# Forward pass of a mixed-attention transformer stack over 256 tokens

A Trainium2 kernel in Tile, and a series of changes to it. Each change is traced through the code, then its result is given.

The 256 tokens are handled as two token tiles of 128 rows, each driven by Python generators that yield the tag of the next weight unit; `merge` runs an attention generator beside a projection. Weights arrive by DMA in the `wr` ring and are split by ScalarE and VectorE into a high and a low part in the `w` ring, and `mm3` multiplies them with three matmuls. PSUM is divided by tag for each token tile: one `mm` bank, one `tr` bank and two `a` banks, which makes eight banks for both. Attention writes scores to `a`, `softmax` moves them to `se` tiles in SBUF, `pTs` transposes them through `tr`, and value matmuls collect into another `a` tile. The framework generates the semaphores from the tile accesses, and a tile takes its slot at its first write.

## The inputs

The reference program's inputs, by name, type and shape:

~~~text
x: float32 [1, 256, 1024]
ffn1_norm: float32 [1, 1024]
ffn1_w_gu: float32 [1, 1024, 5504]
ffn1_w_down: float32 [1, 2752, 1024]
mix_norm: float32 [1, 1024]
w_in: float32 [1, 1024, 3352]
cmp_pos_k: float32 [1, 32, 64]
cmp_pos_v: float32 [1, 32, 64]
cmp_k_w1: float32 [1, 2048, 256]
cmp_k_w2: float32 [1, 256, 64]
cmp_v_w1: float32 [1, 2048, 256]
cmp_v_w2: float32 [1, 256, 64]
hgrn_lower_bound: float32 [1, 512]
hgrn_out_norm: float32 [1, 128]
w_out: float32 [1, 1024, 1024]
ffn2_norm: float32 [1, 1024]
ffn2_w_gu: float32 [1, 1024, 5504]
ffn2_w_down: float32 [1, 2752, 1024]
final_norm: float32 [1024]
p_2: float32 [2, 1, 256, 256]
ffn1_w_in_2: float32 [2, 1024, 5632]
ffn1_w_out_2: float32 [2, 2816, 1024]
ffn2_w_in_2: float32 [2, 1024, 5632]
ffn2_w_out_2: float32 [2, 2816, 1024]
ln_g_2: float32 [2, 4, 1024]
ln_b_2: float32 [2, 4, 1024]
ple_w_gate_2: float32 [2, 1024, 1024]
ple_b_gate_2: float32 [2, 1024]
ple_w_proj_2: float32 [2, 256, 1024]
fox_w_in_2: float32 [1, 1024, 3088]
fox_b_f_2: float32 [1, 16]
fox_w_o_2: float32 [1, 1024, 1024]
mla_w_dq_2: float32 [1, 1024, 384]
mla_q_norm_2: float32 [1, 384]
mla_w_uq_2: float32 [1, 384, 16, 192]
mla_w_o_2: float32 [1, 2048, 1024]
kv_w_down_2: float32 [1024, 320]
kv_norm_2: float32 [256]
kv_w_up_2: float32 [256, 16, 256]
~~~

## The kernel

This version passes the check below. Parts that the changes do not touch are left out, as marked.

~~~python
import math
from collections import deque
import numpy as np
import concourse.bacc as bacc
import concourse.bass as bass
import concourse.tile as tile
from concourse import mybir
from concourse.bass_utils import run_bass_kernel_spmd
FT = mybir.dt.float32
FR = mybir.dt.float32r
U8 = mybir.dt.uint8
AF = mybir.ActivationFunctionType
OP = mybir.AluOpType
PSUM = bass.MemoryType.PSUM
D = 1024
S = 256
P = 128
F1 = 2752
F2 = 2816
ALPHA = 4.0 ** 0.25
NEG = -1e30
HEADS = [0, 4, 1, 5, 2, 6, 3, 7]
FV = [0, 5, 10, 16]
LEVELS = [2, 4, 8, 16, 32, 64]
AHEAD = 2
N_WR = 6
N_S2 = 20
N_W = 42
N_SE = 8
HP = 100
HALF = 512
W_WO = 4
W_FO = 0
W_PG = 0
LAG0 = 1
RAMP = 8
PRE = 1
L_F1 = 5
L_F2 = 3
L_G1 = 5
L_G2 = 4
L_PL = 5
L_KD = 5
L_FX = 3
L_FO = 4
L_WO = 3
L_MO = 6
L_ML = 5
# ... lines 49 to 51 left out
    def up(c):
        f0 = 256 * c
        fw = min(256, F - f0)
        cols = [(f0, f0 + fw), (F + f0, F + f0 + fw)]
        return [(tag + "u", "s", [(wg, P * k, P * k + P, cols) for k in (2 * j, 2 * j + 1)])
                for j in range(4)]
    def down(c):
        f0 = 256 * c
        fw = min(256, F - f0)
        return [(tag + "d", "s", [(wd, f0 + r, min(f0 + r + P, F), [(0, D)])])
                for r in range(0, fw, P)]
# ... lines 63 to 66 left out
def col_units(tag, w, cols, K, per):
    ks = list(range(K // P))
    return [(tag, "s", [(w, P * k, P * k + P, cols) for k in ks[i:i + per]])
            for i in range(0, len(ks), per)]
def out_units(tag, w, rows, wide):
    out = [(tag, "s", [(w, r0, r1, [(0, D)])]) for r0, r1 in rows[:wide]]
    rest = rows[wide:]
    for c in (0, 512):
        out += [(tag, "s", [(w, r0, r1, [(c, c + 512)]) for r0, r1 in rest[i:i + 2]])
                for i in range(0, len(rest), 2)]
    return out
def row_blocks(n):
    return [(P * i, P * i + P) for i in range(n)]
def head_cols(base, heads, w, stride=None, off=0):
    return [(base + (stride or w) * h + off, base + (stride or w) * h + off + w) for h in heads]
def plan(a):
    un = ffn_units("f1", a["ffn1_w_gu"][0], a["ffn1_w_down"][0], F1)
    w = a["w_in"][0]
    gl = [(1280 + 3 * h + b, 1280 + 3 * h + b + 1) for b in range(3) for h in HEADS]
    un += col_units("hf", w, [(1816, 2328)], D, 2)
    un += col_units("hq", w, [(1304, 1816)], D, 2)
# ... lines 88 to 100 left out
    for l in range(2):
# ... lines 102 to 106 left out
            def fv(i):
                cols = [(2048 + 64 * FV[i], 2048 + 64 * FV[i + 1])]
                return col_units("fv", w, [(3072, 3088)] * (i == 0) + cols, D, 2)
# ... lines 110 to 114 left out
        else:
            uq = a["mla_w_uq_2"][0].reshape(384, 16 * 192)
            up = a["kv_w_up_2"].reshape(256, 16 * 256)
            def kv(g):
                hs = range(4 * g, 4 * g + 4)
                return (col_units("mk", up, head_cols(0, hs, 128, 256), 256, 2)
                        + col_units("mv", up, head_cols(0, hs, 128, 256, 128), 256, 2))
            def q(g):
                return col_units("mq", uq, head_cols(0, range(4 * g, 4 * g + 4), 128, 192), 384, 2)
            def qr(g):
                return col_units("qr", uq, head_cols(0, range(8 * g, 8 * g + 8), 64, 192, 128), 384, 2)
            un += kv(0) + col_units("dq", a["mla_w_dq_2"][0], [(0, 384)], D, 2)
# ... lines 127 to 133 left out
def slice_shape(sl):
    w, r0, r1, cols = sl
    return (P if r1 is None else r1 - r0), sum(c1 - c0 for c0, c1 in cols)
def unit_halves(slices):
    out, full = [], HALF
    for i, sl in enumerate(slices):
        w = slice_shape(sl)[1]
        for c0 in range(0, w, HALF):
            n = min(HALF, w - c0)
            if full + n > HALF:
                out.append([])
                full = 0
            out[-1].append((i, c0, c0 + n, full))
            full += n
    return out, [h[-1][3] + h[-1][2] - h[-1][1] for h in out]
# ... lines 149 to 164 left out
def constants():
# ... lines 166 to 185 left out
    c["base"] = (r[:, None] // 2 == r[None, :] // 2) & (r[:, None] <= r[None, :])
    c["fsel"] = (r[:, None] == np.arange(16)[None, :]) | (r[:, None] == 32 + np.arange(16)[None, :])
    inv = np.float32(10000.0) ** (-np.arange(32, dtype=np.float32) * np.float32(2.0 / 64))
    ang = (np.arange(S, dtype=np.float32)[:, None] * inv[None, :]).astype(np.float32)
# ... lines 190 to 204 left out
def merge(main, side, per=1):
    ret = None
    try:
        tag = next(main)
        while True:
            u = yield tag
            tag = main.send(u)
# ... lines 212 to 218 left out
def urgent(f):
    def g(self, *a, **k):
        with self.tc.high_priority(offset=HP):
            return f(self, *a, **k)
    return g
class Net:
    def __init__(self, nc, tc, sb, ps, a, units, offs):
        self.nc, self.tc, self.sb, self.ps, self.a = nc, tc, sb, ps, a
        self.units, self.offs = units, offs
        self.c = {}
        self.nw = 0
        self.live = deque()
        self.sh = {}
        self.uid = 0
    def t(self, tag, shape, bufs, dt=FT):
        self.uid += 1
        return self.sb.tile(shape, dt, name=f"{tag}_{self.uid}", tag=tag, bufs=bufs)
    def s2(self, cols=512, dt=FT):
        return self.t("s2", [P, cols], N_S2, dt)
    def wt(self, dt=FT):
        return self.t("w", [P, HALF], N_W, dt)
    def keep(self, w, n, dt=FT):
        return self.t("keep", [P, n, w], 5, dt)
    def col(self, n=1):
        return self.t("col", [P, n], 26)
    def pt(self, tag, cols=512):
        self.uid += 1
        return self.ps.tile([P, cols], FT, name=f"{tag}{self.T}_{self.uid}", tag=f"{tag}{self.T}",
                            bufs={"mm": 1, "tr": 1, "a": 2}[tag])
    def load_unit(self, n):
        nc = self.nc
        tag, kind, slices = self.units[n]
        out = [[] for _ in slices]
        o = self.offs[n]
        todo = []
        for h, w in zip(*unit_halves(slices)):
            src = self.a["wp"][o:o + P * w].rearrange("(p w) -> p w", p=P)
            o += P * w
            r = self.wt() if kind == "r" else self.t("wr", [P, HALF], N_WR)
            nc.sync.dma_start(r[:, 0:w], src)
            todo.append((h, w, r))
        for h, w, r in todo:
            if kind == "r":
                hi, lo = r, None
            else:
                hi, lo = self.wt(FR), self.wt(FR)
                nc.scalar.activation(hi[:, 0:w], r[:, 0:w], AF.Copy)
                nc.vector.tensor_tensor(lo[:, 0:w], r[:, 0:w], hi[:, 0:w].bitcast(FT), op=OP.subtract)
            for i, c0, c1, at in h:
                rows = slice_shape(slices[i])[0]
                out[i].append(tuple(None if t is None else t[0:rows, at:at + c1 - c0] for t in (hi, lo)))
        return tag, [p[0] if len(p) == 1 else p for p in out]
    def preload(self, n):
        while self.nw < n:
            self.live.append((self.nw, self.load_unit(self.nw)))
            self.nw += 1
    def get_unit(self, n, tag):
        self.preload(min(n + 1 + AHEAD, len(self.units)))
        for i, u in self.live:
            if i == n:
                assert u[0] == tag, (n, u[0], tag)
                return u[1]
        raise AssertionError((n, tag))
    def drop_units(self, n):
        while self.live and self.live[0][0] < n:
            self.live.popleft()
    def mm3(self, out, x, w, start, stop):
        xh, xl = x
        wh, wl = w
        mm = self.nc.tensor.matmul
        mm(out, xh, wh, start=start, stop=False)
        mm(out, xh, wl, start=False, stop=False)
        mm(out, xl, wh, start=False, stop=stop)
    def split(self, hi, lo, src):
        self.nc.scalar.activation(hi, src, AF.Copy)
        self.nc.vector.tensor_tensor(lo, src, hi.bitcast(FT), op=OP.subtract)
    def tr(self, out, src):
        n = src.shape[0]
        self.nc.tensor.transpose(out, src, self.c["ident"][0:n, 0:n])
    def xt_tiles(self, n=8):
        hi = self.t("xh", [P, n, P], 4, FR)
        lo = self.t("xl", [P, n, P], 4, FR)
        return hi, lo
    @urgent
    def to_xT(self, halves, dst=None, k0=0):
        hi, lo = dst or self.xt_tiles()
        for j, h in enumerate(halves):
            pz = self.pt("mm" if j else "tr")
            for i in range(4):
                self.tr(pz[:, P * i:P * i + P], h[:, P * i:P * i + P])
            k = k0 + 4 * j
            self.split(hi[:, k:k + 4, :], lo[:, k:k + 4, :],
                       pz.rearrange("p (k t) -> p k t", t=P))
        return hi, lo
    def dense(self, tag, xT, n_units, N, nk=8, mid=None, bank="mm"):
# ... lines 314 to 324 left out
        return pz
    def out_proj(self, tag, xTs, n, wide, done, banks=("a", "a")):
        accs = [self.pt(b) for b in banks]
        def mm(j, k, w):
            hi, lo = xTs[k // 8]
            self.mm3(accs[j], (hi[:, k % 8, :], lo[:, k % 8, :]), w, k == 0, k == n - 1)
# ... lines 331 to 343 left out
    def half_proj(self, tag, xTs, acc, ks, start, stop):
        for i in range(0, len(ks), 2):
            u = yield tag
            for k, w in zip(ks[i:i + 2], u):
                hi, lo = xTs[k // 8]
                m = k % 8
                self.mm3(acc, (hi[:, m, :], lo[:, m, :]), w, start and k == ks[0], stop and k == ks[-1])
    def rest_proj(self, tag, xTs, acc, ks, order, done):
        yield from self.half_proj(tag, xTs, acc, ks, False, True)
        done(0, acc)
        acc = self.pt("a")
        yield from self.half_proj(tag, xTs, acc, order, True, True)
        done(1, acc)
    def gain(self, key, use=True):
        if key in self.small:
            return self.small[key]
# ... lines 360 to 371 left out
        return e[0]
    def rstd(self, ms, eps, mul=1.0, extra=None, dst=None):
        r = self.col(ms.shape[1]) if dst is None else dst
        nc = self.nc
        if extra is not None:
            nc.vector.tensor_scalar(r, ms, extra, eps, op0=OP.add, op1=OP.add)
        elif mul == 1.0:
            nc.vector.tensor_scalar(r, ms, eps, None, op0=OP.add)
        else:
            nc.vector.tensor_scalar(r, ms, eps, mul, op0=OP.add, op1=OP.mult)
        n = ms.shape[1]
        nc.gpsimd.tensor_tensor(r, r, self.c["mhalf"][:, 0:n], op=OP.pow)
        return r
# ... lines 385 to 400 left out
    def rms_xT(self, src, key, vs=None):
        gb = self.gain(key)
        hs = [self.s2(), self.s2()]
        self.rms(src, gb, hs, vs=vs)
        return self.to_xT(hs)
    @urgent
    def scaled_xT(self, src, key, vs):
        nc = self.nc
        gb = self.gain(key)
        hs = [self.s2(), self.s2()]
        for j, h in enumerate(hs):
            cs = slice(512 * j, 512 * j + 512)
            nc.vector.tensor_tensor(h, src[:, cs], gb[:, cs], op=OP.mult)
        return self.to_xT(hs), self.scales(vs)
    def scales(self, vs):
        r = self.rstd(vs[0], 1e-6, extra=vs[1])
        sc = self.t("sc", [P, 2], 4)
        self.nc.vector.tensor_scalar(sc[:, 0:1], r, 0.5, None, op0=OP.mult)
        self.nc.vector.tensor_tensor(sc[:, 1:2], r, r, op=OP.mult)
        return sc
# ... lines 421 to 472 left out
    def residual(self, x, c, kind):
        st = {"s": [], "v": []}
        def done(j, acc, in1=None):
            with self.tc.high_priority(offset=HP):
                cs = slice(512 * j, 512 * j + 512)
                s = self.col() if kind == "ln" else None
                self.nc.vector.scalar_tensor_tensor(x[:, cs], acc, c, x[:, cs], op0=OP.mult, op1=OP.add,
                                                    accum_out=s)
                st["s"].append(s)
                self.half_stats(kind, j, x, st)
        return st, done
    def ffn(self, tag, xT, F, done, hook=None, sc=None):
# ... lines 485 to 488 left out
        def up(c):
# ... lines 490 to 493 left out
            t, h = w[:, 0:fw], w[:, 256:256 + fw]
            nc.scalar.activation(t, pz[:, 0:fw], AF.Tanh, scale=0.5 if sc is None else sc[:, 0:1])
            nc.vector.scalar_tensor_tensor(t, t, 1.0, pz[:, 0:fw], op0=OP.add, op1=OP.mult)
            if sc is None:
                nc.vector.tensor_tensor(h, t, pz[:, fw:2 * fw], op=OP.mult)
            else:
# ... lines 500 to 502 left out
        def turn(c):
# ... lines 504 to 506 left out
            tp = self.pt("tr")
            rows = []
            for i, f in enumerate(range(0, fw, P)):
                n = min(P, fw - f)
                rows.append(n)
                self.tr(tp[0:n, P * i:P * i + P], h[:, f:f + n])
            hT = self.s2(dt=FR)
            if rows == [P, P]:
                self.split(hT[:, 0:256], hT[:, 256:512], tp[:, 0:256])
            else:
                for i, n in enumerate(rows):
                    self.split(hT[0:n, P * i:P * i + P], hT[0:n, 256 + P * i:256 + P * i + P],
                               tp[0:n, P * i:P * i + P])
            hts[c] = (hT, rows)
        def down(c):
            if c == 0:
                accs.extend((self.pt("a"), self.pt("a")))
            hT, rows = hts.pop(c)
            ws = []
            for i, n in enumerate(rows):
                (w,) = yield tag + "d"
                ws.append(w)
                if c < nch - 1:
                    part(c, hT, rows, i, w, (0, 1))
            if c == nch - 1:
                for j in range(2):
                    for i, w in enumerate(ws):
                        part(c, hT, rows, i, w, (j,))
                    done(j, accs[j])
        def part(c, hT, rows, i, w, js):
            n = rows[i]
            x = (hT[0:n, P * i:P * i + P], hT[0:n, 256 + P * i:256 + P * i + P])
            for j in js:
                self.mm3(accs[j], x, w[j], c == 0 and i == 0, c == nch - 1 and i == len(rows) - 1)
        yield from up(0)
        for c in range(1, nch):
            yield from up(c)
            if c == 3 and hook:
                yield from hook()
            yield from down(c - 1)
        turn(nch - 1)
        yield from down(nch - 1)
    def softmax(self, s, bias, scale, kn, sm):
        nc = self.nc
        e = self.t("se", [P, S], N_SE)
        nm = self.col()
        nc.vector.tensor_tensor_reduce(e[:, 0:kn], s, bias, scale=-scale, scalar=1e30,
                                       op0=OP.add, op1=OP.min, accum_out=nm)
        nc.scalar.activation(e[:, 0:kn], e[:, 0:kn], AF.Exp, bias=nm, scale=-1.0, accum_out=sm)
        return e
    def pTs(self, es, kn):
        per = min(len(es), 512 // kn)
        out = []
        for b in range(0, len(es), per):
            tp = self.pt("tr")
            for n, e in enumerate(es[b:b + per]):
                for i in range(0, kn, P):
                    self.tr(tp[:, kn * n + i:kn * n + i + P], e[:, i:i + P])
            o = self.t("pT", [P, 512], 2)
            if b % (2 * per):
                self.nc.vector.tensor_copy(o[:, 0:per * kn], tp[:, 0:per * kn])
            else:
                self.nc.scalar.activation(o[:, 0:per * kn], tp[:, 0:per * kn], AF.Copy)
            out += [o[:, kn * n:kn * n + kn] for n in range(per)]
        return out
    def mask(self, name, T):
        m = self.c[name]
        return m[:, P:S] if T == 0 else m
    def mixer1(self, T, xT, done):
        nc, sh, c = self.nc, self.sh, self.c
        kn = P * (T + 1)
        tk = slice(P * T, P * T + P)
        oT = self.xt_tiles()
        pz = yield from self.dense("hf", xT, 4, 512)
# ... lines 581 to 591 left out
        for h in range(4):
            nc.tensor.matmul(bp[:, P * h:P * h + P], logf[:, P * h:P * h + P], c["tri"],
                             start=True, stop=True)
        bT = self.s2()
        nc.scalar.activation(bT, bp, AF.Copy)
# ... lines 597 to 715 left out
        def pair(w):
            return w.rearrange("p (n l) -> p n l", l=2)
# ... lines 718 to 733 left out
            def v(w):
                return w.rearrange("p (n two l) -> p n two l", two=2, l=L)
            def cv(w):
                return w.rearrange("p (n l) -> p n l", l=L)
# ... lines 738 to 769 left out
    def hgrn_out(self, T, xT, hg, oT):
# ... lines 771 to 778 left out
        for h in range(4):
            hs = slice(P * h, P * h + P)
            nc.tensor.matmul(op[:, hs], hg["in"][:, hs], v[:, hs], start=True, stop=T == 0)
            if T == 1:
                nc.tensor.matmul(op[:, hs], hg["x"][:, hs], sh["hv"][:, hs], start=False, stop=True)
        o = self.s2()
        nc.scalar.activation(o, op, AF.Copy)
        junk = self.s2()
        ms = self.col(4)
        for h in range(4):
            hs = slice(P * h, P * h + P)
            nc.scalar.activation(junk[:, hs], op[:, hs], AF.Square, scale=P ** -0.5,
                                 accum_out=ms[:, h:h + 1])
        r = self.rstd(ms, 1e-6, 4.0)
        pz = yield from self.dense("hg", xT, 4, 512)
        def h4(w):
            return w.rearrange("p (h d) -> p h d", h=4)
# ... lines 796 to 798 left out
        nc.vector.scalar_tensor_tensor(s, s, 1.0, pz, op0=OP.add, op1=OP.mult)
        nc.vector.tensor_tensor(h4(s), h4(s), gb[:, 0:P].unsqueeze(1).to_broadcast([P, 4, P]), op=OP.mult)
        nc.vector.tensor_tensor(h4(o), h4(o), r.unsqueeze(2).to_broadcast([P, 4, P]), op=OP.mult)
        nc.vector.tensor_tensor(o, o, s, op=OP.mult)
        self.to_xT([o], oT, 4)
    def nsa_proj(self, T, xT, nsa):
# ... lines 805 to 816 left out
        nqT = self.s2().rearrange("p (i t) -> p i t", i=4)
        nc.vector.tensor_tensor(nqT, tp.rearrange("p (i t) -> p i t", i=4),
                                c["qsc"].unsqueeze(2).to_broadcast([P, 4, P]), op=OP.mult)
        nsa["q"] = nqT
        pz = yield from self.dense("vv", xT, 4, 280)
        nc.scalar.activation(sh["nv"][:, T, :], pz[:, 0:256], AF.Copy)
        gt = self.t("gt", [P, 24], 2)
        nc.scalar.activation(gt, pz[:, 256:280], AF.Tanh, scale=0.5)
        nc.vector.tensor_scalar(gt, gt, 0.5, 0.5, op0=OP.mult, op1=OP.add)
        nsa["g"] = gt
    def nsa_attn(self, T, nsa, oT):
        nc, sh, c = self.nc, self.sh, self.c
        kn = P * (T + 1)
        q, gt = nsa["q"], nsa["g"]
        osum = self.s2()
        def coef(sm, br, half=None):
            n, o = (8, 8 * br) if half is None else (4, 8 * br + 4 * half)
            r = self.col(8)[:, 0:n]
            nc.vector.reciprocal(r, sm)
            nc.vector.tensor_tensor(r, r, gt[:, o:o + n], op=OP.mult)
            return r
        def add(op, r, first=False, half=None):
            h0, n = (0, 8) if half is None else (4 * half, 4)
            dst = osum[:, 64 * h0:64 * (h0 + n)]
            t = dst if first else self.s2()[:, 0:64 * n]
            nc.vector.tensor_tensor(t.rearrange("p (h d) -> p h d", h=n),
                                    op[:, 0:64 * n].rearrange("p (h d) -> p h d", h=n),
                                    r.unsqueeze(2).to_broadcast([P, n, 64]), op=OP.mult)
            if not first:
                nc.vector.tensor_tensor(dst, dst, t, op=OP.add)
        alibi = self.mask("alibi", T)
        for br in range(2):
            for half in range(2):
                sm4 = self.col(4)
                sps = [self.pt("a") for _ in range(2)]
                for ii in range(2):
                    for par, sp in enumerate(sps):
                        rows = slice(64 * par, 64 * par + 64)
                        nc.tensor.matmul(sp[:, 256 * ii:256 * ii + kn], q[rows, 2 * half + ii, :],
                                         sh["nkT"][rows, br, 0:kn], start=True, stop=True)
                es = []
                for ii in range(2):
                    for par, sp in enumerate(sps):
                        hh = 2 * ii + par
                        slope = 2.0 ** -(HEADS[4 * half + hh] + 1)
                        es.append((hh, self.softmax(sp[:, 256 * ii:256 * ii + kn], alibi, slope, kn,
                                                    sm4[:, hh:hh + 1])))
                yield
                op = self.pt("a")
                for j, ((hh, e), pT) in enumerate(zip(es, self.pTs([e for _, e in es], kn))):
                    for kt in range(T + 1):
                        nc.tensor.matmul(op[:, 64 * hh:64 * hh + 64], pT[:, P * kt:P * kt + P],
                                         sh["nv"][:, kt, P * br + 64 * (hh % 2):P * br + 64 * (hh % 2) + 64],
                                         start=kt == 0, stop=kt == T)
                    if j == 1:
                        yield
                add(op, coef(sm4, 1 + br, half), br == 0, half)
                yield
        sp = self.pt("a")
        for i in range(4):
            nc.tensor.matmul(sp[:, 32 * i:32 * i + 32], q[:, i, :],
                             sh["kcb"].rearrange("p g b -> p (g b)"), start=True, stop=True)
        def h8(w):
            return w.rearrange("p (h b) -> p h b", h=8)
        s = self.t("se", [P, S], N_SE)[:, 0:128]
        nc.vector.tensor_tensor(h8(s), h8(sp[:, 0:128]),
                                c["dc"][:, 16 * T:16 * T + 16].unsqueeze(1).to_broadcast([P, 8, 16]),
                                op=OP.add)
        nc.vector.tensor_tensor(h8(s), h8(s), c["slope"].unsqueeze(2).to_broadcast([P, 8, 16]),
                                op=OP.mult)
        mx = self.col(8)
        nc.vector.tensor_reduce(mx, h8(s), axis=mybir.AxisListType.X, op=OP.max)
        nc.vector.tensor_tensor(h8(s), h8(s), mx.unsqueeze(2).to_broadcast([P, 8, 16]), op=OP.subtract)
        nc.scalar.activation(s, s, AF.Exp)
        sm = self.col(8)
        nc.vector.tensor_reduce(sm, h8(s), axis=mybir.AxisListType.X, op=OP.add)
        r = coef(sm, 0)
        if T == 0:
            nc.vector.tensor_scalar(r, r, c["valid"], None, op0=OP.mult)
        yield
        pT, = self.pTs([s], P)
        op = self.pt("a")
        nc.tensor.matmul(op, pT[:, 0:P], sh["vbd"].rearrange("p h d -> p (h d)"), start=True, stop=True)
        add(op, r)
        yield
        self.to_xT([osum], oT, 0)
    def fox(self, T, xT, done):
        nc, sh, c = self.nc, self.sh, self.c
        kn = P * (T + 1)
        tk = slice(P * T, P * T + P)
        oT = self.xt_tiles()
        def val(i, bank="mm"):
            n, o = 64 * (FV[i + 1] - FV[i]), 16 if i == 0 else 0
            pz = yield from self.dense("fv", xT, 4, o + n, bank=bank)
            v = self.s2()
            nc.scalar.activation(v[:, 0:n], pz[:, o:o + n], AF.Copy)
            for h in range(FV[i], FV[i + 1]):
                sh["fv", h, T] = v[:, 64 * (h - FV[i]):64 * (h - FV[i]) + 64]
            return pz
        pz = yield from val(0, "a")
        z, l = self.col(16), self.col(16)
        nc.vector.tensor_tensor(z, pz[:, 0:16], self.bf, op=OP.add)
        nc.scalar.activation(l, z, AF.Abs)
        nc.scalar.activation(l, l, AF.Exp, scale=-1.0)
        v = nc.vector
        y, y2, w = self.col(16), self.col(16), self.col(16)
        v.tensor_scalar(y, l, 2.0, None, op0=OP.add)
        v.reciprocal(y, y)
        v.tensor_tensor(y, y, l, op=OP.mult)
        v.tensor_tensor(y2, y, y, op=OP.mult)
        v.tensor_scalar(w, y2, 1.0 / 17, None, op0=OP.mult)
        for k in range(15, 1, -2):
            v.scalar_tensor_tensor(w, w, 1.0 / k, y2, op0=OP.add, op1=OP.mult)
        v.scalar_tensor_tensor(w, w, 1.0, y, op0=OP.add, op1=OP.mult)
        v.tensor_scalar(l, w, 2.0, None, op0=OP.mult)
        ls = self.t("ls", [P, 16], 2)
        nc.vector.scalar_tensor_tensor(ls, z, 0.0, l, op0=OP.min, op1=OP.subtract)
        cp = self.pt("tr")
        nc.tensor.matmul(cp[:, 0:16], c["tri"], ls, start=True, stop=T == 0)
        if T == 0:
            sh["ls"] = ls
            sh["ncT"] = self.keep(S, 1, FR)[:, 0, :]
        else:
            nc.tensor.matmul(cp[:, 0:16], c["ones"], sh["ls"], start=False, stop=True)
        ncp = self.t("se", [P, S], N_SE)
        nc.gpsimd.memset(ncp[:, 0:P], 0.0)
        for j in (0, 32):
            nc.vector.tensor_scalar(ncp[:, j:j + 16], cp[:, 0:16], -1.0, None, op0=OP.mult)
        tp = self.pt("tr")
        self.tr(tp[:, 0:P], ncp[:, 0:P])
        ncT = sh["ncT"]
        nc.scalar.activation(ncT[:, tk], tp[:, 0:P], AF.Copy)
        nc.vector.tensor_tensor(ncT[32:64, tk], tp[32:64, 0:P], ncT[32:64, tk].bitcast(FT), op=OP.subtract)
        st = {}
        def proj(g):
            pz = yield from self.dense("fqk", xT, 4, 512)
            qk = self.s2()
            nc.scalar.activation(qk, pz, AF.Copy)
            tp = self.pt("tr")
            for i in range(4):
                self.tr(tp[:, P * i:P * i + P], qk[:, P * i:P * i + P])
            qT = self.s2()[:, 0:256].rearrange("p (i t) -> p i t", i=2)
            nc.scalar.activation(qT, tp[:, 0:256].rearrange("p (i t) -> p i t", i=2), AF.Copy, scale=0.125)
            if T == 0:
                sh["fk", g] = self.s2().rearrange("p (i t) -> p i t", i=2)
            nc.vector.tensor_copy(sh["fk", g][:, :, tk], tp[:, 256:512].rearrange("p (i t) -> p i t", i=2))
            st["q", g] = qT
            if g in (1, 2):
                yield from val(g)
        def attn(g):
            caus = self.mask("caus", T)
            q, k = st["q", g], sh["fk", g]
            if g % 2 == 0:
                st["on"] = self.s2()
            on = st["on"][:, 256 * (g % 2):256 * (g % 2) + 256]
            sm4 = self.col(4)
            es = []
            sps = [self.pt("a") for _ in range(2)]
            for par, sp in enumerate(sps):
                for p in range(2):
                    h = 4 * g + 2 * p + par
                    nc.tensor.matmul(sp[:, 256 * p:256 * p + kn], self.fsel[:, h:h + 1].to_broadcast([P, P]),
                                     sh["ncT"][:, 0:kn], start=p == 0, stop=False)
            for p in range(2):
                for par, sp in enumerate(sps):
                    rows = slice(64 * par, 64 * par + 64)
                    nc.tensor.matmul(sp[:, 256 * p:256 * p + kn], q[rows, p, :], k[rows, p, 0:kn],
                                     start=False, stop=p == 1)
            for p in range(2):
                for par, sp in enumerate(sps):
                    hh = 2 * p + par
                    es.append((hh, self.softmax(sp[:, 256 * p:256 * p + kn], caus, 1.0, kn,
                                                sm4[:, hh:hh + 1])))
                yield
            op = self.pt("a")
            for j, ((hh, e), pT) in enumerate(zip(es, self.pTs([e for _, e in es], kn))):
                for kt in range(T + 1):
                    nc.tensor.matmul(op[:, 64 * hh:64 * hh + 64], pT[:, P * kt:P * kt + P],
                                     sh["fv", 4 * g + hh, kt],
                                     start=kt == 0, stop=kt == T)
                if j == 1:
                    yield
            r = self.col(4)
            nc.vector.reciprocal(r, sm4)
            nc.vector.tensor_tensor(on.rearrange("p (h d) -> p h d", h=4),
                                    op[:, 0:256].rearrange("p (h d) -> p h d", h=4),
                                    r.unsqueeze(2).to_broadcast([P, 4, 64]), op=OP.mult)
            if g % 2 == 1:
                self.to_xT([st["on"]], oT, 4 * (g // 2))
            yield
# ... lines 1007 to 1012 left out
    def rope(self, out, src, T, n, r=1.0):
# ... lines 1014 to 1019 left out
        mul = nc.vector.scalar_tensor_tensor
        mul(o, v, r, cos.unsqueeze(1).to_broadcast([P, n, 64]), op0=OP.mult, op1=OP.mult)
        for a, b in ((0, 32), (32, 0)):
            mul(w[:, :, a:a + 32], v[:, :, b:b + 32], r,
                sin[:, a:a + 32].unsqueeze(1).to_broadcast([P, n, 32]), op0=OP.mult, op1=OP.mult)
        nc.vector.tensor_tensor(o, o, w, op=OP.add)
    def shared_kv(self, T, xT):
        nc, sh = self.nc, self.sh
        tk = slice(P * T, P * T + P)
        pz = yield from self.dense("kd", xT, 3, 320)
        if T == 0:
            for n in ("ckh", "ckl"):
                sh[n] = self.keep(S, 2, FR)
            sh["krT"] = self.keep(S, 1)[:, 0, :]
        ck = self.s2()
        kv = self.s2()
# ... lines 1036 to 1046 left out
        self.tr(tp[:, 0:P], kr[:, 0:P])
        nc.scalar.activation(sh["krT"][:, tk], tp[:, 0:P], AF.Copy)
    def mla_kv(self, T, g):
        nc, sh = self.nc, self.sh
# ... lines 1051 to 1053 left out
        if T == 0:
            for p in range(2):
                pz = self.pt("a" if p and g < 2 else "mm")
                for hh in range(2):
                    hs = slice(P * (2 * p + hh), P * (2 * p + hh) + P)
                    o = pz[:, S * hh:S * hh + S]
                    for k in range(2):
                        wh, wl = u[k]
                        xh, xl = sh["ckh"][:, k, :], sh["ckl"][:, k, :]
                        nc.tensor.matmul(o, wh[:, hs], xh, start=k == 0, stop=False)
                        nc.tensor.matmul(o, wh[:, hs], xl, start=False, stop=False)
                        nc.tensor.matmul(o, wl[:, hs], xh, start=False, stop=k == 1)
                kT = self.s2()
                nc.scalar.activation(kT, pz, AF.Copy)
                sh["mk", g, p] = kT
        pz = yield from self.dense("mv", ckv, 1, 512, nk=2)
        v = self.s2()
        nc.scalar.activation(v, pz, AF.Copy)
        sh["mv", g, T] = v
    def mla(self, T, xT, done):
        nc, sh = self.nc, self.sh
        kn = P * (T + 1)
        tk = slice(P * T, P * T + P)
        pz = yield from self.dense("dq", xT, 4, 384, bank="a")
        with self.tc.high_priority(offset=HP):
            q = self.s2()
            nc.vector.tensor_tensor(q[:, 0:384], pz[:, 0:384], self.gain("mla_q_norm_2")[:, 0:384], op=OP.mult)
            ms, junk = self.col(), self.s2()
            nc.scalar.activation(junk[:, 0:384], pz[:, 0:384], AF.Square, scale=384 ** -0.5, accum_out=ms)
            rq = self.rstd(ms, 1e-6, dst=self.t("rq", [P, 1], 2))
            tp = self.pt("tr")
            for i in range(3):
# ... lines 1086 to 1089 left out
        cq = (ch, cl)
        qr = []
        def proj_qr(g):
            pz = yield from self.dense("qr", cq, 2, 512, nk=3)
            w = self.s2()
            self.rope(w, pz, T, 8, rq)
            tp = self.pt("tr")
            for i in range(4):
                self.tr(tp[:, P * i:P * i + P], w[:, P * i:P * i + P])
            r = self.s2()
            nc.scalar.activation(r, tp, AF.Copy)
            qr.append(r.rearrange("p (i t) -> p i t", i=4))
        oTs = [self.xt_tiles(), self.xt_tiles()]
        st = {}
        def proj_q(g):
            pz = yield from self.dense("mq", cq, 2, 512, nk=3, bank="mm" if g else "a")
            w = self.s2()
            nc.scalar.activation(w, pz, AF.Identity, scale=rq)
            tp = self.pt("tr")
            for i in range(4):
                self.tr(tp[:, P * i:P * i + P], w[:, P * i:P * i + P])
            nc.scalar.activation(w, tp, AF.Copy)
            st["q", g] = w
        def attn(g):
            caus = self.mask("caus", T)
            q = st["q", g]
            sps = [self.pt("a") for _ in range(2)]
            for par, sp in enumerate(sps):
                for p in range(2):
                    hh = 2 * p + par
                    nc.tensor.matmul(sp[:, S * p:S * p + kn], q[:, P * hh:P * hh + P],
                                     sh["mk", g, p][:, S * par:S * par + kn], start=p == 0, stop=False)
            for p in range(2):
                for par, sp in enumerate(sps):
                    hh = 2 * p + par
                    rows = slice(64 * par, 64 * par + 64)
                    nc.tensor.matmul(sp[:, S * p:S * p + kn],
                                     qr[g // 2][rows, ((4 * g + hh) % 8) // 2, :],
                                     sh["krT"][rows, 0:kn], start=False, stop=p == 1)
            es = []
            for p in range(2):
                for sp in sps:
                    sm = self.col()
                    e = self.softmax(sp[:, S * p:S * p + kn], caus, 192.0 ** -0.5, kn, sm)
                    nc.vector.reciprocal(sm, sm)
                    nc.vector.tensor_scalar(e[:, 0:kn], e[:, 0:kn], sm, None, op0=OP.mult)
                    es.append(e)
                yield
            op = self.pt("a")
            for hh, pT in enumerate(self.pTs(es, kn)):
                for kt in range(T + 1):
                    nc.tensor.matmul(op[:, P * hh:P * hh + P],
                                     sh["mv", g, kt][:, P * hh:P * hh + P],
                                     pT[:, P * kt:P * kt + P], start=kt == 0, stop=kt == T)
                if hh == 1:
                    yield
            yield
            hi, lo = oTs[g // 2]
            ks = slice(4 * (g % 2), 4 * (g % 2) + 4)
            self.split(hi[:, ks, :], lo[:, ks, :], op.rearrange("p (k t) -> p k t", k=4))
        def seq(*gens):
            for g in gens:
                yield from g
        kv = self.mla_kv
        yield from seq(kv(T, 1), proj_q(0), proj_qr(0))
        yield from merge(seq(proj_qr(1), proj_q(1)), attn(0))
        yield from merge(seq(kv(T, 2), proj_q(2)), attn(1))
        yield from merge(seq(kv(T, 3), proj_q(3)), attn(2))
        acc = self.pt("mm")
        ks = list(range(16))
        yield from merge(self.half_proj("mo", oTs, acc, ks[:8], True, False), attn(3))
        yield from self.rest_proj("mo", oTs, acc, ks[8:], ks, done)
    def ple_proj(self, T, l):
        nc, sh = self.nc, self.sh
        tk = slice(P * T, P * T + P)
        if T == 0:
            raw = self.s2()
            nc.sync.dma_start(raw, self.a["pT"][l])
            ph, pl = self.s2(dt=FR), self.s2(dt=FR)
            self.split(ph, pl, raw)
            sh["p"] = [w.rearrange("p (k t) -> p k t", k=2) for w in (ph, pl)]
        pT = [w[:, :, tk] for w in sh["p"]]
        acc = yield from self.dense("pp", pT, 1, 512, nk=2)
        pr = self.s2()
        nc.scalar.activation(pr, acc, AF.Copy)
        return pT, pr
    def ple(self, T, xT, pT, pr, x, l):
        nc = self.nc
        bg = self.gain(("pb", l))
        st, res = self.residual(x, 0.5 / ALPHA, "ln")
        zs = []
        def gate(j, acc):
            with self.tc.high_priority(offset=HP):
                z = self.s2()
                nc.vector.tensor_tensor(z, acc, bg[:, 512 * j:512 * j + 512], op=OP.add)
                nc.scalar.activation(z, z, AF.Tanh, scale=0.5)
                zs.append(z)
            if j == 0:
                add(0, pr)
        def add(j, p):
            with self.tc.high_priority(offset=HP):
                nc.vector.scalar_tensor_tensor(zs[j], zs[j], 1.0, p, op0=OP.add, op1=OP.mult)
            res(j, zs[j])
        yield from self.out_proj("pg", [xT], 8, W_PG, gate)
        acc = yield from self.dense("pp", pT, 1, 512, nk=2)
        add(1, acc)
        return st
    def net(self, T):
        nc = self.nc
        def halves(w):
            return [w[:, 0:512], w[:, 512:1024]]
        def pre(*keys):
            if T == 0:
                for k in keys:
                    self.gain(k, use=False)
        x = self.x[T]
        def hook():
            if T == 0:
                self.late()
                pre("mix_norm")
            yield from ()
# ... lines 1211 to 1246 left out
    def lag_at(self, n):
        tag = self.units[min(n, len(self.units) - 1)][0]
        return {"f1": L_F1, "f2": L_F2, "g1": L_G1, "g2": L_G2, "pp": L_PL, "pg": L_PL, "kd": L_KD,
                "ff": L_FX, "fq": L_FX, "fv": L_FX, "fo": L_FO, "wo": L_WO, "mo": L_MO,
                "mk": L_ML, "mv": L_ML, "mq": L_ML, "dq": L_ML, "qr": L_ML}.get(tag[0:2], L_M1)
# ... lines 1252 to 1282 left out
def late(n, nc, sb, a, vec, ct):
# ... lines 1284 to 1286 left out
    n.lvl = sb.tile([P, 64 * len(LEVELS)], U8, name="lvl")
    nc.vector.tensor_copy(n.lvl, lf)
    n.c["cpos"] = sb.tile([P, 2, 16], FT, name="cpos")
    nc.sync.dma_start(n.c["cpos"], a["cpos"])
    n.w2 = sb.tile([P, 2, 128], FT, name="w2")
    nc.sync.dma_start(n.w2, a["w2"])
    n.bf = sb.tile([P, 16], FT, name="bf")
    o, w = vec["fox_b_f_2"]
    nc.sync.dma_start(n.bf, a["vec"][o:o + w].rearrange("(o w) -> o w", o=1).broadcast_to([P, w]))
    for k in ("hgrn_out_norm", "kv_norm_2", "mla_q_norm_2"):
        o, w = vec[k]
        n.small[k] = sb.tile([P, w], FT, name=k)
        nc.sync.dma_start(n.small[k], a["vec"][o:o + w].rearrange("(o w) -> o w", o=1).broadcast_to([P, w]))
    n.fsel = sb.tile([P, 16], FR, name="fsel")
    nc.scalar.activation(n.fsel, n.c["fsel"], AF.Copy)
def build(nc, tc, a, units, offs, coff, vec):
    with tc.tile_pool(name="sb", bufs=1) as sb, tc.tile_pool(name="ps", bufs=1, space=PSUM) as ps:
# ... lines 1304 to 1306 left out
        for T in range(2):
            x = sb.tile([P, D], FT, name=f"x{T}")
            xs.append(x)
            if T == 0:
                n.preload(PRE)
                ct = sb.tile([P, a["const"].shape[1]], FT, name="const")
                nc.sync.dma_start(ct[:, 0:P], a["const"][:, 0:P])
                nc.sync.dma_start(x, a["x"][0:P, :])
                n.c["g1"] = sb.tile([P, 8], FT, name="g1")
# ... lines 1316 to 1319 left out
        n.c["mhalf"] = sb.tile([P, 24], FT, name="mhalf")
# ... lines 1321 to 1352 left out
def kernel(**inputs):
    arrays, units, offs, coff, vec = prepare(inputs)
    nc = bacc.Bacc("TRN2", target_bir_lowering=False, num_devices=1, dynamic_dma_scratch_size=1024)
    aps = {k: nc.dram_tensor(k, v.shape, mybir.dt.from_np(v.dtype), kind="ExternalInput").ap()
           for k, v in arrays.items()}
    aps["out"] = nc.dram_tensor("out", (S, D), FT, kind="ExternalOutput").ap()
    with tile.TileContext(nc) as tc:
        build(nc, tc, aps, units, offs, coff, vec)
    r = run_bass_kernel_spmd(nc, [arrays], core_ids=[0])
    return r.results[0]["out"].reshape(1, S, D)
~~~

## The check

Each version is built for the chip and then run in the instruction-level simulator with its race detector on. The run must end, and the outputs must be finite and agree with the reference within bounds. A version can fail by a data race (a PSUM bank conflict among them), a semaphore race, a deadlock, NaN or inf, wrong values, a read of memory that it has not written, or a refusal by the build. The simulator fills memory that was never written with NaN and refuses most reads of bytes that still belong to an earlier tile. Tile gives a tile its slot at its first write; tiles of one tag take their slots in the order in which the code first writes them, while other ready work may be reordered; a deadlock over slots is found when the kernel is built.

## Change 1, to the kernel above

This one passes the check and is taken as given; a later change starts from it.

~~~diff
--- before.py
+++ after.py
@@ -971,19 +971,16 @@
             on = st["on"][:, 256 * (g % 2):256 * (g % 2) + 256]
             sm4 = self.col(4)
             es = []
-            sps = [self.pt("a") for _ in range(2)]
-            for par, sp in enumerate(sps):
+            for par in range(2):
+                sp = self.pt("a")
+                rows = slice(64 * par, 64 * par + 64)
                 for p in range(2):
+                    o = sp[:, 256 * p:256 * p + kn]
                     h = 4 * g + 2 * p + par
-                    nc.tensor.matmul(sp[:, 256 * p:256 * p + kn], self.fsel[:, h:h + 1].to_broadcast([P, P]),
-                                     sh["ncT"][:, 0:kn], start=p == 0, stop=False)
-            for p in range(2):
-                for par, sp in enumerate(sps):
-                    rows = slice(64 * par, 64 * par + 64)
-                    nc.tensor.matmul(sp[:, 256 * p:256 * p + kn], q[rows, p, :], k[rows, p, 0:kn],
-                                     start=False, stop=p == 1)
-            for p in range(2):
-                for par, sp in enumerate(sps):
+                    nc.tensor.matmul(o, q[rows, p, :], k[rows, p, 0:kn], start=True, stop=False)
+                    nc.tensor.matmul(o, self.fsel[:, h:h + 1].to_broadcast([P, P]), sh["ncT"][:, 0:kn],
+                                     start=False, stop=True)
+                for p in range(2):
                     hh = 2 * p + par
                     es.append((hh, self.softmax(sp[:, 256 * p:256 * p + kn], caus, 1.0, kn,
                                                 sm4[:, hh:hh + 1])))
~~~

## Change 2, on top of change 1

This one passes the check and is taken as given; some later changes start from it.

~~~diff
--- before.py
+++ after.py
@@ -25,8 +25,7 @@
 AHEAD = 2
 N_WR = 6
 N_S2 = 20
-N_W = 42
-N_SE = 8
+N_W = 44
 HP = 100
 HALF = 512
 W_WO = 4
@@ -548,7 +547,7 @@
         yield from down(nch - 1)
     def softmax(self, s, bias, scale, kn, sm):
         nc = self.nc
-        e = self.t("se", [P, S], N_SE)
+        e = self.t("se", [P, S], 4)
         nm = self.col()
         nc.vector.tensor_tensor_reduce(e[:, 0:kn], s, bias, scale=-scale, scalar=1e30,
                                        op0=OP.add, op1=OP.min, accum_out=nm)
@@ -829,40 +828,37 @@
         kn = P * (T + 1)
         q, gt = nsa["q"], nsa["g"]
         osum = self.s2()
-        def coef(sm, br, half=None):
-            n, o = (8, 8 * br) if half is None else (4, 8 * br + 4 * half)
-            r = self.col(8)[:, 0:n]
+        def coef(sm, br):
+            r = self.col(8)
             nc.vector.reciprocal(r, sm)
-            nc.vector.tensor_tensor(r, r, gt[:, o:o + n], op=OP.mult)
+            nc.vector.tensor_tensor(r, r, gt[:, 8 * br:8 * br + 8], op=OP.mult)
             return r
-        def add(op, r, first=False, half=None):
-            h0, n = (0, 8) if half is None else (4 * half, 4)
-            dst = osum[:, 64 * h0:64 * (h0 + n)]
-            t = dst if first else self.s2()[:, 0:64 * n]
-            nc.vector.tensor_tensor(t.rearrange("p (h d) -> p h d", h=n),
-                                    op[:, 0:64 * n].rearrange("p (h d) -> p h d", h=n),
-                                    r.unsqueeze(2).to_broadcast([P, n, 64]), op=OP.mult)
+        def add(op, r, first=False):
+            t = osum if first else self.s2()
+            nc.vector.tensor_tensor(t.rearrange("p (h d) -> p h d", h=8),
+                                    op.rearrange("p (h d) -> p h d", h=8),
+                                    r.unsqueeze(2).to_broadcast([P, 8, 64]), op=OP.mult)
             if not first:
-                nc.vector.tensor_tensor(dst, dst, t, op=OP.add)
+                nc.vector.tensor_tensor(osum, osum, t, op=OP.add)
         alibi = self.mask("alibi", T)
         for br in range(2):
+            sm8 = self.col(8)
+            op = self.pt("a")
             for half in range(2):
-                sm4 = self.col(4)
-                sps = [self.pt("a") for _ in range(2)]
-                for ii in range(2):
-                    for par, sp in enumerate(sps):
-                        rows = slice(64 * par, 64 * par + 64)
-                        nc.tensor.matmul(sp[:, 256 * ii:256 * ii + kn], q[rows, 2 * half + ii, :],
+                es = []
+                for par in range(2):
+                    sp = self.pt("a")
+                    rows = slice(64 * par, 64 * par + 64)
+                    for ii in range(2):
+                        i = 2 * half + ii
+                        nc.tensor.matmul(sp[:, 256 * ii:256 * ii + kn], q[rows, i, :],
                                          sh["nkT"][rows, br, 0:kn], start=True, stop=True)
-                es = []
-                for ii in range(2):
-                    for par, sp in enumerate(sps):
-                        hh = 2 * ii + par
-                        slope = 2.0 ** -(HEADS[4 * half + hh] + 1)
+                    for ii in range(2):
+                        hh = 2 * (2 * half + ii) + par
+                        slope = 2.0 ** -(HEADS[hh] + 1)
                         es.append((hh, self.softmax(sp[:, 256 * ii:256 * ii + kn], alibi, slope, kn,
-                                                    sm4[:, hh:hh + 1])))
-                yield
-                op = self.pt("a")
+                                                    sm8[:, hh:hh + 1])))
+                    yield
                 for j, ((hh, e), pT) in enumerate(zip(es, self.pTs([e for _, e in es], kn))):
                     for kt in range(T + 1):
                         nc.tensor.matmul(op[:, 64 * hh:64 * hh + 64], pT[:, P * kt:P * kt + P],
@@ -870,15 +866,15 @@
                                          start=kt == 0, stop=kt == T)
                     if j == 1:
                         yield
-                add(op, coef(sm4, 1 + br, half), br == 0, half)
                 yield
+            add(op, coef(sm8, 1 + br), br == 0)
         sp = self.pt("a")
         for i in range(4):
             nc.tensor.matmul(sp[:, 32 * i:32 * i + 32], q[:, i, :],
                              sh["kcb"].rearrange("p g b -> p (g b)"), start=True, stop=True)
         def h8(w):
             return w.rearrange("p (h b) -> p h b", h=8)
-        s = self.t("se", [P, S], N_SE)[:, 0:128]
+        s = self.t("se", [P, S], 4)[:, 0:128]
         nc.vector.tensor_tensor(h8(s), h8(sp[:, 0:128]),
                                 c["dc"][:, 16 * T:16 * T + 16].unsqueeze(1).to_broadcast([P, 8, 16]),
                                 op=OP.add)
@@ -938,7 +934,7 @@
             sh["ncT"] = self.keep(S, 1, FR)[:, 0, :]
         else:
             nc.tensor.matmul(cp[:, 0:16], c["ones"], sh["ls"], start=False, stop=True)
-        ncp = self.t("se", [P, S], N_SE)
+        ncp = self.t("se", [P, S], 4)
         nc.gpsimd.memset(ncp[:, 0:P], 0.0)
         for j in (0, 32):
             nc.vector.tensor_scalar(ncp[:, j:j + 16], cp[:, 0:16], -1.0, None, op0=OP.mult)
~~~

## Change 3, on top of change 2

~~~diff
--- before.py
+++ after.py
@@ -1106,37 +1106,32 @@
         def attn(g):
             caus = self.mask("caus", T)
             q = st["q", g]
-            sps = [self.pt("a") for _ in range(2)]
-            for par, sp in enumerate(sps):
+            op = self.pt("a")
+            for par in range(2):
+                sp = self.pt("a")
+                es = []
+                rows = slice(64 * par, 64 * par + 64)
                 for p in range(2):
                     hh = 2 * p + par
-                    nc.tensor.matmul(sp[:, S * p:S * p + kn], q[:, P * hh:P * hh + P],
-                                     sh["mk", g, p][:, S * par:S * par + kn], start=p == 0, stop=False)
-            for p in range(2):
-                for par, sp in enumerate(sps):
-                    hh = 2 * p + par
-                    rows = slice(64 * par, 64 * par + 64)
-                    nc.tensor.matmul(sp[:, S * p:S * p + kn],
-                                     qr[g // 2][rows, ((4 * g + hh) % 8) // 2, :],
-                                     sh["krT"][rows, 0:kn], start=False, stop=p == 1)
-            es = []
-            for p in range(2):
-                for sp in sps:
+                    o = sp[:, S * p:S * p + kn]
+                    nc.tensor.matmul(o, q[:, P * hh:P * hh + P],
+                                     sh["mk", g, p][:, S * par:S * par + kn], start=True, stop=False)
+                    nc.tensor.matmul(o, qr[g // 2][rows, ((4 * g + hh) % 8) // 2, :],
+                                     sh["krT"][rows, 0:kn], start=False, stop=True)
+                for p in range(2):
                     sm = self.col()
                     e = self.softmax(sp[:, S * p:S * p + kn], caus, 192.0 ** -0.5, kn, sm)
                     nc.vector.reciprocal(sm, sm)
                     nc.vector.tensor_scalar(e[:, 0:kn], e[:, 0:kn], sm, None, op0=OP.mult)
                     es.append(e)
                 yield
-            op = self.pt("a")
-            for hh, pT in enumerate(self.pTs(es, kn)):
-                for kt in range(T + 1):
-                    nc.tensor.matmul(op[:, P * hh:P * hh + P],
-                                     sh["mv", g, kt][:, P * hh:P * hh + P],
-                                     pT[:, P * kt:P * kt + P], start=kt == 0, stop=kt == T)
-                if hh == 1:
-                    yield
-            yield
+                for p, pT in enumerate(self.pTs(es, kn)):
+                    hh = 2 * p + par
+                    for kt in range(T + 1):
+                        nc.tensor.matmul(op[:, P * hh:P * hh + P],
+                                         sh["mv", g, kt][:, P * hh:P * hh + P],
+                                         pT[:, P * kt:P * kt + P], start=kt == 0, stop=kt == T)
+                yield
             hi, lo = oTs[g // 2]
             ks = slice(4 * (g % 2), 4 * (g % 2) + 4)
             self.split(hi[:, ks, :], lo[:, ks, :], op.rearrange("p (k t) -> p k t", k=4))
~~~

This change makes `attn` in `mla` score, normalise, transpose and multiply by values one `par` at a time, collecting all heads in one `op`. Two things are to be checked: whether the two `a` slots can serve `op` and the second `sp` in their first-write order, and whether every head's columns of `op` are written once, from its own `pT`, before `split` reads them.

`op = self.pt("a")` is called first, but its first write is the value matmul of `par` 0. The first writes of one round are therefore `sp`, `op`, second `sp`. The first `sp` is read only by its two `softmax` calls, which stand before the yield that precedes `op`. When the second `sp` is written, `op` holds one of the two `a` slots and the other is free. The generators merged with `attn` take no `a` slot: `proj_qr`, `proj_q` with `g` above 0 and `mla_kv` with `g` 2 or 3 use `mm`, and `half_proj` writes an `mm` tile. The previous round's `op` was read by `split` at that round's end.

`es` restarts for each `par` and holds `p` 0 and 1. `per` is `min(2, 512 // kn)`, which is 2 for both values of `kn`, so `pTs` returns two slices and `hh = 2 * p + par` names the head of each. `par` 0 writes blocks 0 and 2 of `op`, `par` 1 writes blocks 1 and 3. Each block closes at `kt == T` before the next opens, so `split` reads four blocks, each written once.

Verdict: it passes the check.

Result: the version passed the check.

## Change 4, on top of change 2

~~~diff
--- before.py
+++ after.py
@@ -1106,22 +1106,19 @@
         def attn(g):
             caus = self.mask("caus", T)
             q = st["q", g]
-            sps = [self.pt("a") for _ in range(2)]
-            for par, sp in enumerate(sps):
+            op = self.pt("a")
+            for par in range(2):
+                sp = self.pt("a")
+                es = []
+                rows = slice(64 * par, 64 * par + 64)
                 for p in range(2):
                     hh = 2 * p + par
-                    nc.tensor.matmul(sp[:, S * p:S * p + kn], q[:, P * hh:P * hh + P],
-                                     sh["mk", g, p][:, S * par:S * par + kn], start=p == 0, stop=False)
-            for p in range(2):
-                for par, sp in enumerate(sps):
-                    hh = 2 * p + par
-                    rows = slice(64 * par, 64 * par + 64)
-                    nc.tensor.matmul(sp[:, S * p:S * p + kn],
-                                     qr[g // 2][rows, ((4 * g + hh) % 8) // 2, :],
-                                     sh["krT"][rows, 0:kn], start=False, stop=p == 1)
-            es = []
-            for p in range(2):
-                for sp in sps:
+                    o = sp[:, S * p:S * p + kn]
+                    nc.tensor.matmul(o, q[:, P * hh:P * hh + P],
+                                     sh["mk", g, p][:, S * par:S * par + kn], start=True, stop=False)
+                    nc.tensor.matmul(o, qr[g // 2][rows, ((4 * g + hh) % 8) // 2, :],
+                                     sh["krT"][rows, 0:kn], start=False, stop=True)
+                for p in range(2):
                     sm = self.col()
                     e = self.softmax(sp[:, S * p:S * p + kn], caus, 192.0 ** -0.5, kn, sm)
                     nc.vector.reciprocal(sm, sm)
~~~

This change makes `attn` in `mla` compute scores and softmax one `par` at a time, creating `sp` and `es` inside that loop, and leaves the value stage as it was. Two things are to be checked: whether each score group in `sp` is complete before the next `start=True` in its bank, and whether `es`, as `pTs` receives it, holds all four heads in the order `hh` counts.

Each `p` issues a `start=True` matmul and then a `stop=True` matmul on the same columns of `sp`, and only then does the next `p` open its group at column 256. The first group needs no further addition, so cleared written-bits cost it nothing. The scores hold.

`es = []` stands inside `for par in range(2)`. At `par` 1 it drops the two tiles of `par` 0, so after the loop `es` holds heads 1 and 3 only. `pTs(es, kn)` returns two slices, and `enumerate` gives `hh` 0 and 1. The `op` made after the loop is written in columns 0 to 255 and nowhere else.

`split` then reads `op.rearrange("p (k t) -> p k t", k=4)`, all 512 columns. In token tile 0 columns 256 to 511 of that `a0` bank still belong to an earlier `a0` tile, and the simulator refuses the read. There is a second fault: heads 0 and 1 use the probabilities of heads 1 and 3, which only the comparison at the end would show. A chip would copy stale bytes.

Verdict: it reads memory that it has not written, or goes out of bounds.

Result: the version read memory that it had not written, or went out of bounds.

~~~text
RuntimeError: Attempt to read data for psum tensor a0_3892_14107 (id: 476) accessed memory that's potentially conflicting with
  - a0_3803_13816 (line 245, 
~~~

## Change 5, to the kernel above

~~~diff
--- before.py
+++ after.py
@@ -245,6 +245,9 @@
         self.uid += 1
         return self.ps.tile([P, cols], FT, name=f"{tag}{self.T}_{self.uid}", tag=f"{tag}{self.T}",
                             bufs={"mm": 1, "tr": 1, "a": 2}[tag])
+    def after(self, i, j):
+        self.tc.add_manual_dep(i.ins, j.ins.name, mybir.DependencyInfo(
+            mybir.DependencyClass.Sync, mybir.DependencyReason.DATA), reason="both banks free")
     def load_unit(self, n):
         nc = self.nc
         tag, kind, slices = self.units[n]
@@ -839,12 +842,14 @@
             h0, n = (0, 8) if half is None else (4 * half, 4)
             dst = osum[:, 64 * h0:64 * (h0 + n)]
             t = dst if first else self.s2()[:, 0:64 * n]
-            nc.vector.tensor_tensor(t.rearrange("p (h d) -> p h d", h=n),
-                                    op[:, 0:64 * n].rearrange("p (h d) -> p h d", h=n),
-                                    r.unsqueeze(2).to_broadcast([P, n, 64]), op=OP.mult)
+            i = nc.vector.tensor_tensor(t.rearrange("p (h d) -> p h d", h=n),
+                                        op[:, 0:64 * n].rearrange("p (h d) -> p h d", h=n),
+                                        r.unsqueeze(2).to_broadcast([P, n, 64]), op=OP.mult)
             if not first:
                 nc.vector.tensor_tensor(dst, dst, t, op=OP.add)
+            return i
         alibi = self.mask("alibi", T)
+        freed = None
         for br in range(2):
             for half in range(2):
                 sm4 = self.col(4)
@@ -852,8 +857,11 @@
                 for ii in range(2):
                     for par, sp in enumerate(sps):
                         rows = slice(64 * par, 64 * par + 64)
-                        nc.tensor.matmul(sp[:, 256 * ii:256 * ii + kn], q[rows, 2 * half + ii, :],
-                                         sh["nkT"][rows, br, 0:kn], start=True, stop=True)
+                        m = nc.tensor.matmul(sp[:, 256 * ii:256 * ii + kn], q[rows, 2 * half + ii, :],
+                                             sh["nkT"][rows, br, 0:kn], start=True, stop=True)
+                        if freed is not None:
+                            self.after(m, freed)
+                            freed = None
                 es = []
                 for ii in range(2):
                     for par, sp in enumerate(sps):
@@ -870,7 +878,7 @@
                                          start=kt == 0, stop=kt == T)
                     if j == 1:
                         yield
-                add(op, coef(sm4, 1 + br, half), br == 0, half)
+                freed = add(op, coef(sm4, 1 + br, half), br == 0, half)
                 yield
         sp = self.pt("a")
         for i in range(4):
~~~

This change adds `after`, which records a manual Sync dependency, and uses it in `nsa_attn` between the first score matmul of a round and the previous round's `add`. Two things are to be checked: whether the edge makes the matmul wait for the `add` rather than the reverse, and whether everything that `add` needs can finish while that matmul and later `a` tiles are held back.

`self.after(m, freed)` passes `m.ins` as the instruction and `freed.ins.name` as a name. `freed` is the multiply that `add` returned one round earlier, the only reader of that round's `op`. The edge runs from `m` to it, and in this framework the instruction that an edge runs from waits for the one it runs to, so the wait points back in code order. Its class is `Sync`, as a PE matmul behind a VectorE instruction requires. `freed = None` follows, so four rounds carry three edges.

The multiply needs the `op` matmuls, `sm4`, `gt`, a `col` for `r` and the `s2` tile it writes, all of which come before `m` in the code. Tag `a` has two slots per token tile. The last `softmax` of the first `sp` first writes its `se` tile behind a `softmax` of the second `sp`, and tiles of one tag take their slots in the order of their first writes, so both slots must be theirs, and the second `sp` cannot be written until this same multiply has released `op`. That write is the matmul directly behind `m`, with no yield between. The edge moves an existing wait forward by one matmul. An `a` tile later in the code follows both `sps` and stood behind the multiply already. Nothing the multiply needs lies behind `m`, so no circle closes.

Verdict: it passes the check.

Result: the version passed the check.

## Change 6, on top of change 5

~~~diff
--- before.py
+++ after.py
@@ -979,19 +979,16 @@
             on = st["on"][:, 256 * (g % 2):256 * (g % 2) + 256]
             sm4 = self.col(4)
             es = []
-            sps = [self.pt("a") for _ in range(2)]
-            for par, sp in enumerate(sps):
+            for par in range(2):
+                sp = self.pt("a")
+                rows = slice(64 * par, 64 * par + 64)
                 for p in range(2):
+                    o = sp[:, 256 * p:256 * p + kn]
                     h = 4 * g + 2 * p + par
-                    nc.tensor.matmul(sp[:, 256 * p:256 * p + kn], self.fsel[:, h:h + 1].to_broadcast([P, P]),
-                                     sh["ncT"][:, 0:kn], start=p == 0, stop=False)
-            for p in range(2):
-                for par, sp in enumerate(sps):
-                    rows = slice(64 * par, 64 * par + 64)
-                    nc.tensor.matmul(sp[:, 256 * p:256 * p + kn], q[rows, p, :], k[rows, p, 0:kn],
-                                     start=False, stop=p == 1)
-            for p in range(2):
-                for par, sp in enumerate(sps):
+                    nc.tensor.matmul(o, q[rows, p, :], k[rows, p, 0:kn], start=True, stop=False)
+                    nc.tensor.matmul(o, self.fsel[:, h:h + 1].to_broadcast([P, P]), sh["ncT"][:, 0:kn],
+                                     start=False, stop=True)
+                for p in range(2):
                     hh = 2 * p + par
                     es.append((hh, self.softmax(sp[:, 256 * p:256 * p + kn], caus, 1.0, kn,
                                                 sm4[:, hh:hh + 1])))
~~~

This change makes `attn` in `fox` take one `sp` at a time, with the query-key matmul opening each group and the `fsel` matmul closing it before softmax. Two things are to be checked: whether `start=True` on the second column half of `sp` preserves the first half's finished scores, and whether the `a` tiles, first written in the new order across the yields, can always get a slot.

The scores of one `par` fill columns `0:kn` and `256:256 + kn` of one bank, on all 128 partitions. For `p` 0 the query-key matmul opens with `start=True` and `fsel` adds with `stop=True`; `p` 1 follows. The Trainium skill's page "PSUM — Partial Sum Buffer" describes what the second `start=True` clears: the written-bits of the bank in every quadrant written, and no data. The first half receives no further matmul, so its sums stay until `softmax` reads them.

A round first writes its `a` tiles as `sp`, second `sp`, `op`. Each `sp` has both of its `tensor_tensor_reduce` readers ahead of the yield that precedes the next `a` tile, and `op` is read by the `on` multiply before the last yield. In code order one `a` tile of `attn` is live at a time, against two slots. The printed `proj`, and the `val(g)` it calls, take `mm` and `tr`. Those readers need `se` slots: a round keeps four tiles until `pTs`, so both token tiles hold at most eight, which is `N_SE`. Every wait of `attn` for an `a` or `se` slot points to earlier code.

Verdict: it passes the check.

Result: the version passed the check.
